# A change to a kernel

A Trainium2 kernel in Tile for eight cores. Each change is traced through the code before it is run; then its result is given, and at the end why.

## The inputs

From the reference program:

~~~python
D_MODEL = 1024
BATCH = 1
SEQ = 256
DEPTH = 2
HEAD_DIM = 64
A_HEADS = 8
A_KV_RANK = 128
IDX_HEADS = 4
IDX_DIM = 64
IDX_TOPK_MAX = 256
B_HEADS = 8
C_HEADS = 16
MOBA_BLOCK = 256
MOBA_TOPK = 3
Q_BLOCK = 128
D_FF = -(-8 * D_MODEL // (3 * 256)) * 256
DEEPNORM_ALPHA = (2 * DEPTH) ** 0.25
DEEPNORM_BETA = (8 * DEPTH) ** -0.25
EVEN_IN = A_HEADS * HEAD_DIM + A_KV_RANK + IDX_HEADS * IDX_DIM + IDX_DIM + IDX_HEADS + 3 * B_HEADS * HEAD_DIM
ODD_IN = 3 * C_HEADS * HEAD_DIM
NEG = -1e30
kernel_name = "hybrid_dsa_stickbreak_moba_deepnorm"
_drawn_inputs = setup_float32
def setup_float32(seed: int = 0) -> dict:
    key = jax.random.key(0)
    ks = jax.random.split(key, 16)
    n_even = (DEPTH + 1) // 2
    n_odd = DEPTH // 2
    f32 = jnp.float32
    nrm = lambda k, shp, s: jax.random.normal(k, shp, f32) * s
    return {
        "x": jax.random.normal(ks[0], (BATCH, SEQ, D_MODEL), f32),
        "even_w_in": nrm(ks[1], (n_even, D_MODEL, EVEN_IN), D_MODEL ** -0.5),
        "even_kv_norm": 1.0 + nrm(ks[2], (n_even, A_KV_RANK), 0.05),
        "even_w_uk": nrm(ks[3], (n_even, A_HEADS, HEAD_DIM, A_KV_RANK), A_KV_RANK ** -0.5),
        "even_w_uv": nrm(ks[4], (n_even, A_HEADS, A_KV_RANK, HEAD_DIM), A_KV_RANK ** -0.5),
        "even_w_out": nrm(ks[5], (n_even, D_MODEL, D_MODEL), D_MODEL ** -0.5 * DEEPNORM_BETA),
        "odd_w_in": nrm(ks[6], (n_odd, D_MODEL, ODD_IN), D_MODEL ** -0.5),
        "odd_w_out": nrm(ks[7], (n_odd, D_MODEL, D_MODEL), D_MODEL ** -0.5 * DEEPNORM_BETA),
        "ln_mix_g": 1.0 + nrm(ks[8], (DEPTH, D_MODEL), 0.05),
        "ln_mix_b": nrm(ks[9], (DEPTH, D_MODEL), 0.02),
        "ffn_gate": nrm(ks[10], (DEPTH, D_MODEL, D_FF), D_MODEL ** -0.5),
        "ffn_up": nrm(ks[11], (DEPTH, D_MODEL, D_FF), D_MODEL ** -0.5),
        "ffn_down": nrm(ks[12], (DEPTH, D_FF, D_MODEL), D_FF ** -0.5 * DEEPNORM_BETA),
        "ln_ffn_g": 1.0 + nrm(ks[13], (DEPTH, D_MODEL), 0.05),
        "ln_ffn_b": nrm(ks[14], (DEPTH, D_MODEL), 0.02),
    }
def setup_float32(seed=0):
    import zlib
    import numpy as np
    out = dict(_drawn_inputs(seed))
    spreads = {}
    factors = {'even_kv_norm': 8.0}
    for name, (base, spread) in spreads.items():
        noise = np.random.default_rng([zlib.crc32(name.encode()), seed]).standard_normal(out[name].shape)
        drawn = base * np.exp(spread * noise) if base else spread * noise
        out[name] = __import__('jax').numpy.asarray(drawn.astype(out[name].dtype))
    for name, factor in factors.items():
        out[name] = (out[name] * factor).astype(out[name].dtype)
    return out
def setup_inputs():
    return {k: jnp.asarray(v).astype(jnp.bfloat16) for k, v in setup_float32(0).items()}
~~~

## The kernel

This version passes the check below.

~~~python
import numpy as np
import ml_dtypes
import concourse.bass as bass
from concourse import mybir
AF = mybir.ActivationFunctionType
ALU = mybir.AluOpType
AX = mybir.AxisListType
BF = mybir.dt.bfloat16
F32 = mybir.dt.float32
NEG = -1e30
SELV = -3e38
ALPHA = 4 ** 0.25
ALL = ("core_a", "core_b", "hbm")
RG = [list(range(8))]
def input_shard_spec():
    return {
        "even_w_uk": (None, ALL, None, None),
        "even_w_uv": (None, ALL, None, None),
        "ffn_gate": (None, None, ALL),
        "ffn_up": (None, None, ALL),
    }
def _consts():
    bf = ml_dtypes.bfloat16
    q = np.arange(128)
    ident = np.eye(128, dtype=np.float32)
    causal = np.where(q[None, :] <= q[:, None], 0.0, NEG)
    strict = np.where(q[None, :] < q[:, None], 0.0, NEG)
    a_hi = np.float32(bf(ALPHA))
    a_lo = np.float32(bf(ALPHA - a_hi))
    shared = np.concatenate(
        [ident, causal, strict, np.full((128, 128), 1.0 / 1024), np.full((128, 128), 1.0 / 128),
         ident * a_hi, ident * a_lo], axis=1).astype(np.float32).astype(bf)
    aug = np.zeros((8, 2, 3 * 128 + 256), np.float32)
    for r in range(8):
        sl = [2.0 ** -(r + 1), 2.0 ** (-(2 * r + 1) / 2), 2.0 ** (-(2 * r + 2) / 2)]
        for i, s in enumerate(sl):
            hi = np.float32(bf(np.float32(s)))
            lo = np.float32(bf(np.float32(s) - hi))
            aug[r, 0, i * 128:(i + 1) * 128] = hi
            aug[r, 1, i * 128:(i + 1) * 128] = lo
        aug[r, :, 384:] = np.arange(256)
    aug = aug.astype(bf)
    cm = np.zeros((8, 32, 384), np.float32)
    cm[:, np.arange(128) % 32, 256 + np.arange(128)] = 1.0
    for r in range(8):
        qq = 16 * r + np.arange(32) % 16 + 128 * (np.arange(32) // 16)
        cm[r, :, 0:256] = np.where(np.arange(256)[None, :] <= qq[:, None], 0.0, NEG)
    lane = np.arange(128)
    d = np.zeros((128, 36), np.float32)
    d[lane, lane % 32] = 1.0
    d[lane, 32 + lane // 32] = 1.0
    return shared, aug, cm, d
def kernel(tc, ins, outs):
    nc = tc.nc
    V, A, G, T = nc.vector, nc.scalar, nc.gpsimd, nc.tensor
    shared_np, aug_np, cm_np, d_np = _consts()
    shared_d = nc.inline_tensor(shared_np, name="k_shared")
    aug_d = nc.inline_tensor(aug_np, name="k_aug")
    cm_d = nc.inline_tensor(cm_np, name="k_cm")
    d_d = nc.inline_tensor(d_np, name="k_delta")
    x, out = ins["x"], outs[0]
    win, wodd = ins["even_w_in"], ins["odd_w_in"]
    with tc.sbuf_pool(name="sb", bufs=1) as P, tc.psum_pool(name="ps", bufs=8) as PP:
        def ps(dt=F32):
            return PP.tile([128, 512 if dt == F32 else 1024], dt, name="psb", tag="ps")
        def sb(shape, dt, name, **kw):
            return P.tile(shape, dt, name=name, **kw)
        pid_s = nc.sync.partition_id()
        pid_a = nc.scalar.partition_id()
        cst = sb([128, 7 * 128], BF, "cst")
        nc.scalar.dma_start(out=cst[:], in_=shared_d[:, :])
        xo = sb([32, 1024], BF, "xo")
        nc.scalar.dma_start(out=xo[:], in_=x[0, bass.ds(pid_a * 32, 32), :])
        xq = sb([32, 1024], BF, "xq")
        for t in range(2):
            nc.scalar.dma_start(out=xq[16 * t:16 * t + 16, :], in_=x[0, bass.ds(pid_a * 16 + 128 * t, 16), :])
        xa = sb([128, 2, 1024], BF, "xa")
        xr = x[0].rearrange("(t p) f -> p t f", p=128)
        nc.sync.dma_start(out=xa[:], in_=xr)
        wi = sb([128, 8, 324], BF, "wi")
        winr = win[0].rearrange("(c p) f -> p c f", p=128)
        nc.sync.dma_start(out=wi[:], in_=winr[:, :, 640:964])
        dd = sb([128, 36], F32, "dd")
        nc.scalar.dma_start(out=dd[:], in_=d_d[:, :])
        cmt = sb([32, 384], F32, "cmt")
        nc.scalar.dma_start(out=cmt[:], in_=cm_d[bass.ds(pid_a, 1)].rearrange("a p f -> (a p) f"))
        aug = sb([2, 640], BF, "aug")
        nc.scalar.dma_start(out=aug[:], in_=aug_d[bass.ds(pid_a, 1)].rearrange("a p f -> (a p) f"))
        rows = sb([65, 128], BF, "rows")
        for i, nm in enumerate(("ln_mix_g", "ln_mix_b", "ln_ffn_g", "ln_ffn_b")):
            nc.scalar.dma_start(out=rows[16 * i:16 * i + 16, :], in_=ins[nm].rearrange("l (c p) -> (l c) p", p=128))
        nc.scalar.dma_start(out=rows[64:65, :], in_=ins["even_kv_norm"][:, :])
        wuk = sb([64, 128], BF, "wuk")
        nc.scalar.dma_start(out=wuk[:], in_=ins["even_w_uk"][0, 0])
        wuv = sb([128, 64], BF, "wuv")
        nc.scalar.dma_start(out=wuv[:], in_=ins["even_w_uv"][0, 0])
        wb = sb([128, 8, 4, 64], BF, "wb")
        for j, off in enumerate((964, 1476, 1988, 0)):
            nc.sync.dma_start(out=wb[:, :, j, :], in_=winr[:, :, bass.ds(pid_s * 64 + off, 64)])
        wc = sb([128, 8, 128], BF, "wc")
        nc.sync.dma_start(out=wc[:], in_=winr[:, :, 512:640])
        def load_wout(src, perm):
            w = sb([128, 8, 1024], BF, "wout", tag="wout")
            if perm:
                nc.sync.dma_start(out=w[0:64], in_=src[0:512, :].rearrange("(c p) f -> p c f", p=64))
                nc.sync.dma_start(out=w[64:128], in_=src[512:1024, :].rearrange("(c p) f -> p c f", p=64))
            else:
                sr = src.rearrange("(c p) f -> p c f", p=128)
                nc.sync.dma_start(out=w[:, 0:4], in_=sr[:, 0:4])
                nc.sync.dma_start(out=w[:, 4:8], in_=sr[:, 4:8])
            return w
        def load_gu(l):
            wg = sb([128, 8, 352], BF, "wg", tag="wg")
            wu = sb([128, 8, 352], BF, "wu", tag="wu")
            nc.sync.dma_start(out=wg[:], in_=ins["ffn_gate"][l].rearrange("(c p) f -> p c f", p=128))
            nc.sync.dma_start(out=wu[:], in_=ins["ffn_up"][l].rearrange("(c p) f -> p c f", p=128))
            return wg, wu
        def load_wd(l):
            w = [P.tile([128, 8, 1024], BF, name="wd%d_%d" % (l, k), tag="wd", bufs=4) for k in range(3)]
            src = ins["ffn_down"][l].rearrange("(r f) n -> f r n", r=8)
            for k in range(3):
                n = 128 if k < 2 else 96
                for g in range(2):
                    nc.sync.dma_start(out=w[k][0:n, 4 * g:4 * g + 4], in_=src[128 * k:128 * k + n, 4 * g:4 * g + 4, :])
            return w
        wout0 = load_wout(ins["even_w_out"][0], True)
        wg0, wu0 = load_gu(0)
        wd0 = load_wd(0)
        wo = sb([128, 8, 3, 128], BF, "wo")
        wor = wodd[0].rearrange("(c p) f -> p c f", p=128)
        for j in range(3):
            nc.sync.dma_start(out=wo[:, :, j, :], in_=wor[:, :, bass.ds(pid_s * 128 + 1024 * j, 128)])
        ident = cst[:, 0:128]
        causal = cst[:, 128:256]
        strict = cst[:, 256:384]
        o1024 = cst[:, 384:512]
        o128 = cst[:, 512:640]
        ahi = cst[:, 640:768]
        alo = cst[:, 768:896]
        neghalf = sb([128, 256], F32, "neghalf")
        G.memset(neghalf[:], -0.5)
        penr = [sb([128, 256], BF, "penr%d" % t) for t in range(2)]
        orv = [sb([128, 8, 32], BF, "orv%d" % l) for l in range(2)]
        hr = [sb([128, 8, 8, 32], BF, "hr%d" % l) for l in range(3)]
        fr = [[sb([128, 8, 32], BF, "fr%d_%d" % (l, k)) for k in range(3)] for l in range(2)]
        outr = sb([128, 8, 256], BF, "outr")
        shared = [t[:] for t in penr] + [t[:] for t in orv] + [t[:] for t in hr] + [t[:] for l in fr for t in l] + [outr[:]]
        with tc.collective(replica_groups=RG, shared_outs=shared, sems=14) as cc:
            sems = list(cc.sems)
            def bcast(dst, src, **kw):
                s = sems.pop(0)
                inc = cc.remote_dma_broadcast_einops(dst, src, remote_sem=s, **kw)
                dd_ = dst.to_physical() if isinstance(dst, bass.MultiPartitionAP) else dst
                cc.wait_inc(s, inc, acquire=[dd_])
            xoT = sb([128, 8, 32], BF, "xoT")
            pt = ps(BF)
            for c in range(8):
                T.transpose(pt[:, 32 * c:32 * c + 32], xo[:, 128 * c:128 * c + 128], ident[0:32, 0:32])
            A.copy(xoT[:].rearrange("p c t -> p (c t)"), pt[:, 0:256])
            xqT = sb([128, 8, 32], BF, "xqT")
            pt = ps(BF)
            for c in range(8):
                T.transpose(pt[:, 32 * c:32 * c + 32], xq[:, 128 * c:128 * c + 128], ident[0:32, 0:32])
            V.tensor_copy(xqT[:].rearrange("p c t -> p (c t)"), pt[:, 0:256])
            xT = sb([128, 8, 256], BF, "xT")
            for g in range(2):
                pt = ps(BF)
                for c in range(4):
                    for t in range(2):
                        T.transpose(pt[:, 256 * c + 128 * t:256 * c + 128 * t + 128],
                                    xa[:, t, 128 * (4 * g + c):128 * (4 * g + c) + 128], ident)
                dst = xT[:, 4 * g:4 * g + 4, :].rearrange("p c t -> p (c t)")
                V.tensor_copy(dst[:, 0:512], pt[:, 0:512])
                A.copy(dst[:, 512:1024], pt[:, 512:1024])
            pq = ps()
            for h in range(4):
                for c in range(8):
                    T.matmul(pq[0:64, 32 * h:32 * h + 32], lhsT=wi[:, c, 64 * h:64 * h + 64], rhs=xqT[:, c, :],
                             start=(c == 0), stop=(c == 7))
            qi = sb([64, 128], F32, "qi")
            V.tensor_copy(qi[:], pq[0:64, 0:128])
            pw = ps()
            for c in range(8):
                T.matmul(pw[0:32, 0:4], lhsT=xqT[:, c, :], rhs=wi[:, c, 320:324], start=(c == 0), stop=(c == 7))
            w4 = sb([32, 4], F32, "w4")
            V.tensor_copy(w4[:], pw[0:32, 0:4])
            T.matmul(pw[:, 8:12], lhsT=cmt[:, 256:384], rhs=w4[:], start=True, stop=True)
            wl4 = sb([128, 4], F32, "wl4")
            wl = sb([128, 1], F32, "wl")
            V.scalar_tensor_tensor(wl4[:], pw[:, 8:12], 1.0, dd[:, 32:36], ALU.mult, ALU.mult, accum_out=wl[:])
            pk = ps()
            for c in range(8):
                T.matmul(pk[0:64, 0:256], lhsT=wi[:, c, 256:320], rhs=xT[:, c, :], start=(c == 0), stop=(c == 7))
            ki = sb([64, 256], F32, "ki")
            V.tensor_copy(ki[:], pk[0:64, 0:256])
            pd = ps()
            T.matmul(pd[:, 0:256], lhsT=qi[:], rhs=ki[:], start=True, stop=True)
            rl = sb([128, 256], F32, "rl")
            V.tensor_scalar(rl[:], pd[:, 0:256], 0.0, wl[:], ALU.max, ALU.mult)
            pi = ps()
            T.matmul(pi[0:32, 0:256], lhsT=dd[:, 0:32], rhs=rl[:], start=True, stop=True)
            work = sb([32, 256], F32, "work")
            V.tensor_tensor(work[:], pi[0:32, 0:256], cmt[:, 0:256], ALU.add)
            m8 = sb([32, 8, 8], F32, "m8")
            for i in range(8):
                V.max(m8[:, i, :], work[:])
                V.match_replace(work[:], m8[:, i, :], work[:], SELV)
            pen = sb([32, 256], BF, "pen")
            V.tensor_scalar(pen[:], work[:], -2e38, NEG, ALU.is_gt, ALU.mult)
            for t in range(2):
                bcast(penr[t][:], pen[16 * t:16 * t + 16, :], repeat="R q k -> S (R q) k")
            pr = ps(BF)
            T.transpose(pr[:, 0:65], rows[:], ident[0:65, 0:65])
            lnv = sb([128, 65], F32, "lnv")
            A.copy(lnv[:], pr[:, 0:65])
            T.transpose(pr[:, 128:192], wuk[:], ident[0:64, 0:64])
            wukT = sb([128, 64], BF, "wukT")
            A.copy(wukT[:], pr[:, 128:192])
            qk2 = sb([128, 256], BF, "qk2")
            kb = sb([64, 256], BF, "kb")
            p1 = ps()
            for c in range(8):
                T.matmul(p1[0:64, 0:256], lhsT=wb[:, c, 0, :], rhs=xT[:, c, :], start=(c == 0), stop=(c == 7))
            qb = sb([64, 256], BF, "qb")
            A.activation(qb[:], p1[0:64, 0:256], AF.Copy, scale=0.125)
            p1 = ps()
            for c in range(8):
                T.matmul(p1[0:64, 0:256], lhsT=wb[:, c, 1, :], rhs=xT[:, c, :], start=(c == 0), stop=(c == 7))
            A.copy(kb[:], p1[0:64, 0:256])
            vb = sb([128, 2, 64], BF, "vb")
            pv = ps()
            for t in range(2):
                for c in range(8):
                    T.matmul(pv[:, 64 * t:64 * t + 64], lhsT=xT[:, c, 128 * t:128 * t + 128], rhs=wb[:, c, 2, :],
                             start=(c == 0), stop=(c == 7))
            A.copy(vb[:].rearrange("p t d -> p (t d)"), pv[:, 0:128])
            ost = sb([128, 256], BF, "ost")
            pT = [sb([128, 3, 128], BF, "pTs%d" % i) for i in range(2)]
            sticks = []
            for t in range(2):
                K = 128 * (t + 1)
                pz = ps()
                T.matmul(pz[:, 0:K], lhsT=qb[:, 128 * t:128 * t + 128], rhs=kb[:, 0:K], start=True, stop=False)
                T.matmul(pz[:, K - 128:K], lhsT=ident, rhs=strict, start=False, stop=True)
                u = sb([128, K], F32, "u%d" % t)
                A.activation(u[:], pz[:, 0:K], AF.Tanh, scale=0.5)
                G.tensor_scalar(u[:], u[:], -0.5, 0.5, ALU.mult, ALU.add)
                sc = sb([128, K + 1], F32, "sc%d" % t)
                G.memset(sc[:, K:K + 1], 1.0)
                V.tensor_tensor_scan(sc[:, 0:K][:, ::-1], u[:, ::-1], neghalf[:, 0:K], 1.0, ALU.mult, ALU.max)
                a = sb([128, K], BF, "a%d" % t)
                G.tensor_tensor(a[:], sc[:, 1:K + 1], sc[:, 0:K], ALU.subtract)
                sticks.append(a)
            def pv_out(ps_list, v_of, dst):
                pass
            pA = ps()
            for t in range(2):
                for j in range(t + 1):
                    T.matmul(pA[:, 128 * (t + j):128 * (t + j) + 128], lhsT=sticks[t][:, 128 * j:128 * j + 128], rhs=ident,
                             start=True, stop=True)
            A.copy(pT[0][:].rearrange("p a b -> p (a b)"), pA[:, 0:384])
            pO = ps()
            T.matmul(pO[64:128, 0:128], lhsT=vb[:, 0, :], rhs=pT[0][:, 0, :], start=True, stop=True)
            T.matmul(pO[64:128, 128:256], lhsT=vb[:, 0, :], rhs=pT[0][:, 1, :], start=True, stop=False)
            T.matmul(pO[64:128, 128:256], lhsT=vb[:, 1, :], rhs=pT[0][:, 2, :], start=False, stop=True)
            A.copy(ost[64:128, :], pO[64:128, 0:256])
            p1 = ps()
            for c in range(8):
                T.matmul(p1[0:64, 0:256], lhsT=wb[:, c, 3, :], rhs=xT[:, c, :], start=(c == 0), stop=(c == 7))
            qa = sb([64, 256], BF, "qa")
            A.activation(qa[:], p1[0:64, 0:256], AF.Copy, scale=0.125)
            pc = ps()
            for c in range(8):
                T.matmul(pc[:, 0:256], lhsT=wc[:, c, :], rhs=xT[:, c, :], start=(c == 0), stop=(c == 7))
            csq = sb([128, 256], BF, "csq")
            A.activation(csq[:], pc[:, 0:256], AF.Square)
            pss = ps()
            T.matmul(pss[:, 0:256], lhsT=o128, rhs=csq[:], start=True, stop=True)
            cv = sb([128, 256], F32, "cv")
            A.activation(cv[:], pss[:, 0:256], AF.Copy, bias=1e-6)
            crs = sb([128, 256], F32, "crs")
            G.tensor_tensor(crs[:], cv[:], neghalf[:], ALU.pow)
            ckv = sb([128, 256], BF, "ckv")
            V.scalar_tensor_tensor(ckv[:], pc[:, 0:256], lnv[:, 64:65], crs[:], ALU.mult, ALU.mult)
            pke = ps()
            T.matmul(pke[0:64, 0:256], lhsT=wukT[:], rhs=ckv[:], start=True, stop=True)
            ke = sb([64, 256], BF, "ke")
            A.copy(ke[:], pke[0:64, 0:256])
            ve = sb([128, 2, 64], BF, "ve")
            for t in range(2):
                T.matmul(pke[:, 256 + 64 * t:320 + 64 * t], lhsT=ckv[:, 128 * t:128 * t + 128], rhs=wuv[:], start=True, stop=True)
            A.copy(ve[:].rearrange("p t d -> p (t d)"), pke[:, 256:384])
            def softmax_head(qT, kT, si, v_of, pT, pO, po0, extra=None, nm=""):
                lo = ps()
                diags, ps_ = [], []
                lgs = []
                for t in range(2):
                    K = 128 * (t + 1)
                    lg = ps()
                    T.matmul(lg[:, 0:K], lhsT=qT[:, 128 * t:128 * t + 128], rhs=kT[:, 0:K], start=True, stop=False)
                    T.matmul(lg[:, 0:K], lhsT=aug[:, 128 * si:128 * si + 128], rhs=aug[:, 384:384 + K], start=False, stop=False)
                    T.matmul(lg[:, K - 128:K], lhsT=ident, rhs=causal, start=False, stop=(extra is None))
                    lgs.append(lg)
                for t in range(2):
                    K = 128 * (t + 1)
                    lg = lgs[t]
                    if extra is not None:
                        T.matmul(lg[:, 0:K], lhsT=ident, rhs=extra[t][:, 0:K], start=False, stop=True)
                    nm_ = sb([128, 4], F32, "nm%s%d" % (nm, t))
                    V.tensor_reduce(nm_[:, 0:1], lg[:, 0:K], AX.X, ALU.max, negate=True)
                    p = sb([128, K], BF, "p%s%d" % (nm, t))
                    A.activation(p[:], lg[:, 0:K], AF.Exp, bias=nm_[:, 0:1], accum_out=nm_[:, 1:2])
                    V.reciprocal(nm_[:, 2:3], nm_[:, 1:2])
                    dg = sb([128, 128], BF, "dg%s%d" % (nm, t))
                    V.tensor_scalar(dg[:], ident, nm_[:, 2:3], None, ALU.mult)
                    for j in range(t + 1):
                        T.matmul(lo[:, 128 * (t + j):128 * (t + j) + 128], lhsT=p[:, 128 * j:128 * j + 128], rhs=dg[:],
                                 start=True, stop=True)
                    if t == 0:
                        A.copy(pT[:, 0, :], lo[:, 0:128])
                        T.matmul(pO[po0:po0 + 64, 0:128], lhsT=v_of(0), rhs=pT[:, 0, :], start=True, stop=True)
                    else:
                        V.tensor_copy(pT[:, 1:3, :].rearrange("p a b -> p (a b)"), lo[:, 128:384])
                        T.matmul(pO[po0:po0 + 64, 128:256], lhsT=v_of(0), rhs=pT[:, 1, :], start=True, stop=False)
                        T.matmul(pO[po0:po0 + 64, 128:256], lhsT=v_of(1), rhs=pT[:, 2, :], start=False, stop=True)
            pO = ps()
            softmax_head(qa, ke, 0, lambda t: ve[:, t, :], pT[1], pO, 0, extra=penr, nm="a")
            A.copy(ost[0:64, :], pO[0:64, 0:256])
            bcast(orv[0][:], ost[:].rearrange("p (s t) -> p s t", s=8), rearrange="R p S t -> S p R t")
            def layer_norm(py, gi, dst, nm):
                yy = sb([128, 8, 2, 32], BF, "yy" + nm)
                pyv = py[:, 0:256].rearrange("p (c t) -> p c t", c=8)
                A.activation(yy[:, :, 1, :], pyv, AF.Square)
                V.tensor_copy(yy[:, :, 0, :], pyv)
                st = ps()
                for c in range(8):
                    T.matmul(st[:, 0:64], lhsT=o1024, rhs=yy[:, c].rearrange("p a t -> p (a t)"), start=(c == 0), stop=(c == 7))
                mu = sb([128, 4, 32], F32, "mu" + nm)
                A.copy(mu[:, 0, :], st[:, 0:32])
                A.activation(mu[:, 1, :], st[:, 0:32], AF.Square)
                V.scalar_tensor_tensor(mu[:, 2, :], st[:, 32:64], 1e-5, mu[:, 1, :], ALU.add, ALU.subtract)
                G.tensor_tensor(mu[:, 3, :], mu[:, 2, :], neghalf[:, 0:32], ALU.pow)
                xm = sb([128, 8, 32], F32, "xm" + nm)
                V.tensor_tensor(xm[:], pyv, mu[:, 0:1, :].broadcast_to([128, 8, 32]), ALU.subtract)
                V.tensor_tensor(xm[:], xm[:], lnv[:, gi:gi + 8].unsqueeze(2).broadcast_to([128, 8, 32]), ALU.mult)
                V.tensor_tensor(xm[:], xm[:], mu[:, 3:4, :].broadcast_to([128, 8, 32]), ALU.mult)
                V.tensor_tensor(dst, xm[:], lnv[:, gi + 16:gi + 24].unsqueeze(2).broadcast_to([128, 8, 32]), ALU.add)
            def residual(py, hT):
                hf = hT.rearrange("p c t -> p (c t)")
                T.matmul(py[:, 0:256], lhsT=ahi, rhs=hf, start=True, stop=False, skip_group_check=True)
                T.matmul(py[:, 0:256], lhsT=alo, rhs=hf, start=False, stop=False, skip_group_check=True)
            def out_proj(hT, o8, w):
                py = ps()
                residual(py, hT)
                for r in range(8):
                    for c in range(8):
                        T.matmul(py[:, 32 * c:32 * c + 32], lhsT=w[:, r, 128 * c:128 * c + 128], rhs=o8[:, r, :],
                                 start=False, stop=(r == 7), skip_group_check=True)
                return py
            def ffn(l, hall, hT, wg, wu, wd):
                py = ps()
                residual(py, hT)
                for k in range(3):
                    n = 128 if k < 2 else 96
                    pg = ps()
                    for (w, o) in ((wg, 0), (wu, 256)):
                        for c in range(8):
                            T.matmul(pg[0:n, o:o + 256], lhsT=w[:, c, 128 * k:128 * k + n], rhs=hall[:, :, c, :],
                                     start=(c == 0), stop=(c == 7))
                    sg = sb([128, 256], F32, "sg%d" % k)
                    A.activation(sg[0:n, :], pg[0:n, 0:256], AF.Silu)
                    hid = sb([128, 8, 32], BF, "hid%d_%d" % (l, k))
                    V.tensor_tensor(hid[0:n].rearrange("p s t -> p (s t)"), pg[0:n, 256:512], sg[0:n, :], ALU.mult)
                    bcast(fr[l][k][0:n], hid[0:n], rearrange="R p S t -> S p R t")
                for k in range(3):
                    n = 128 if k < 2 else 96
                    for r in range(8):
                        for c in range(8):
                            T.matmul(py[:, 32 * c:32 * c + 32], lhsT=wd[k][0:n, r, 128 * c:128 * c + 128], rhs=fr[l][k][0:n, r, :],
                                     start=False, stop=(k == 2 and r == 7), skip_group_check=True)
                return py
            hT = [sb([128, 8, 32], BF, "hT%d" % i) for i in range(4)]
            py = out_proj(xoT[:], orv[0], wout0)
            layer_norm(py, 0, hT[0][:], "0")
            bcast(hr[0][:], hT[0][:], repeat="R p c t -> S p R c t")
            wout1 = load_wout(ins["odd_w_out"][0], False)
            py = ffn(0, hr[0], hT[0][:], wg0, wu0, wd0)
            wg1, wu1 = load_gu(1)
            wd1 = load_wd(1)
            layer_norm(py, 32, hT[1][:], "1")
            bcast(hr[1][:], hT[1][:], repeat="R p c t -> S p R c t")
            qT = sb([128, 256], BF, "qT1")
            kT = sb([128, 256], BF, "kT1")
            v1 = sb([128, 2, 128], BF, "v1")
            pq = ps()
            for c in range(8):
                T.matmul(pq[:, 0:256], lhsT=wo[:, c, 0, :], rhs=hr[1][:, :, c, :], start=(c == 0), stop=(c == 7))
            A.activation(qT[:], pq[:, 0:256], AF.Copy, scale=0.125)
            pk = ps()
            for c in range(8):
                T.matmul(pk[:, 0:256], lhsT=wo[:, c, 1, :], rhs=hr[1][:, :, c, :], start=(c == 0), stop=(c == 7))
            V.tensor_copy(kT[:], pk[:, 0:256])
            pv = ps()
            for c in range(8):
                T.matmul(pv[:, 0:256], lhsT=wo[:, c, 2, :], rhs=hr[1][:, :, c, :], start=(c == 0), stop=(c == 7))
            vT = sb([128, 256], BF, "vT1")
            A.copy(vT[:], pv[:, 0:256])
            pv = ps(BF)
            for t in range(2):
                T.transpose(pv[:, 128 * t:128 * t + 128], vT[:, 128 * t:128 * t + 128], ident)
            A.copy(v1[:].rearrange("p t d -> p (t d)"), pv[:, 0:256])
            ost1 = sb([128, 256], BF, "ost1")
            for h in range(2):
                pO = ps()
                softmax_head(qT[64 * h:64 * h + 64], kT[64 * h:64 * h + 64], 1 + h,
                             lambda t: v1[:, t, 64 * h:64 * h + 64], pT[h], pO, 64 * h, nm="m%d" % h)
                A.copy(ost1[64 * h:64 * h + 64, :], pO[64 * h:64 * h + 64, 0:256])
            bcast(orv[1][:], ost1[:].rearrange("p (s t) -> p s t", s=8), rearrange="R p S t -> S p R t")
            py = out_proj(hT[1][:], orv[1], wout1)
            layer_norm(py, 8, hT[2][:], "2")
            bcast(hr[2][:], hT[2][:], repeat="R p c t -> S p R c t")
            py = ffn(1, hr[2], hT[2][:], wg1, wu1, wd1)
            layer_norm(py, 40, hT[3][:], "3")
            po = ps(BF)
            for c in range(8):
                T.transpose(po[0:32, 128 * c:128 * c + 128], hT[3][:, c, :], ident)
            of = sb([32, 1024], BF, "of")
            A.copy(of[:, 0:512], po[0:32, 0:512])
            V.tensor_copy(of[:, 512:1024], po[0:32, 512:1024])
            bcast(outr[:], of[:], repeat="R p (b f) -> S (b p) R f", sizes={"b": 4})
            ov = out[0].rearrange("(r p) (b f) -> b p r f", p=32, b=4)
            for b in range(4):
                eng = (nc.sync, nc.scalar)[b % 2]
                eng.dma_start(out=ov[b], in_=outr[32 * b:32 * b + 32])
~~~

## The check

Each version is built for the chip and then run in the instruction-level simulator with its race detector on. The run must end, and the outputs must be finite and agree with the reference within bounds. A version can fail by a data race, a semaphore race, a deadlock, NaN or inf, wrong values, a read of memory that it has not written, or a refusal by the build. The simulator fills memory that was never written with NaN and refuses most reads of bytes that still belong to an earlier tile. Tile gives a tile its slot at its first write; tiles of one tag take their slots in the order in which the code first writes them, while other ready work may be reordered; a deadlock over slots is found when the kernel is built.

## Change 1, to the kernel above

~~~diff
--- before.py
+++ after.py
@@ -68,24 +68,25 @@
         pid_s = nc.sync.partition_id()
         pid_a = nc.scalar.partition_id()
         cst = sb([128, 7 * 128], BF, "cst")
-        nc.scalar.dma_start(out=cst[:], in_=shared_d[:, :])
-        xo = sb([32, 1024], BF, "xo")
-        nc.scalar.dma_start(out=xo[:], in_=x[0, bass.ds(pid_a * 32, 32), :])
+        nc.scalar.dma_start(out=cst[:, 0:128], in_=shared_d[:, 0:128])
         xq = sb([32, 1024], BF, "xq")
         for t in range(2):
             nc.scalar.dma_start(out=xq[16 * t:16 * t + 16, :], in_=x[0, bass.ds(pid_a * 16 + 128 * t, 16), :])
+        wi = sb([128, 8, 324], BF, "wi")
+        winr = win[0].rearrange("(c p) f -> p c f", p=128)
         xa = sb([128, 2, 1024], BF, "xa")
         xr = x[0].rearrange("(t p) f -> p t f", p=128)
         nc.sync.dma_start(out=xa[:], in_=xr)
-        wi = sb([128, 8, 324], BF, "wi")
-        winr = win[0].rearrange("(c p) f -> p c f", p=128)
         nc.sync.dma_start(out=wi[:], in_=winr[:, :, 640:964])
         dd = sb([128, 36], F32, "dd")
         nc.scalar.dma_start(out=dd[:], in_=d_d[:, :])
         cmt = sb([32, 384], F32, "cmt")
         nc.scalar.dma_start(out=cmt[:], in_=cm_d[bass.ds(pid_a, 1)].rearrange("a p f -> (a p) f"))
+        nc.scalar.dma_start(out=cst[:, 128:896], in_=shared_d[:, 128:896])
         aug = sb([2, 640], BF, "aug")
         nc.scalar.dma_start(out=aug[:], in_=aug_d[bass.ds(pid_a, 1)].rearrange("a p f -> (a p) f"))
+        xo = sb([32, 1024], BF, "xo")
+        nc.scalar.dma_start(out=xo[:], in_=x[0, bass.ds(pid_a * 32, 32), :])
         rows = sb([65, 128], BF, "rows")
         for i, nm in enumerate(("ln_mix_g", "ln_mix_b", "ln_ffn_g", "ln_ffn_b")):
             nc.scalar.dma_start(out=rows[16 * i:16 * i + 16, :], in_=ins[nm].rearrange("l (c p) -> (l c) p", p=128))
@@ -99,6 +100,11 @@
             nc.sync.dma_start(out=wb[:, :, j, :], in_=winr[:, :, bass.ds(pid_s * 64 + off, 64)])
         wc = sb([128, 8, 128], BF, "wc")
         nc.sync.dma_start(out=wc[:], in_=winr[:, :, 512:640])
+        def gate(d, on):
+            if on is not None:
+                tc.add_manual_dep(d.ins, on.ins.name, mybir.DependencyInfo(mybir.DependencyClass.Sync, mybir.DependencyReason.DATA), reason="gate")
+        def after(a, b):
+            tc.add_manual_dep(a.ins, b.ins.name, mybir.DependencyInfo(mybir.DependencyClass.NoSync, mybir.DependencyReason.DATA), reason="order")
         def load_wout(src, perm):
             w = sb([128, 8, 1024], BF, "wout", tag="wout")
             if perm:
@@ -115,21 +121,22 @@
             nc.sync.dma_start(out=wg[:], in_=ins["ffn_gate"][l].rearrange("(c p) f -> p c f", p=128))
             nc.sync.dma_start(out=wu[:], in_=ins["ffn_up"][l].rearrange("(c p) f -> p c f", p=128))
             return wg, wu
-        def load_wd(l):
-            w = [P.tile([128, 8, 1024], BF, name="wd%d_%d" % (l, k), tag="wd", bufs=4) for k in range(3)]
+        def alloc_wd(l):
+            return [P.tile([128, 8, 1024], BF, name="wd%d_%d" % (l, k), tag="wd", bufs=4) for k in range(3)]
+        def load_wd(w, l, k, r0, r1, on=None):
             src = ins["ffn_down"][l].rearrange("(r f) n -> f r n", r=8)
-            for k in range(3):
-                n = 128 if k < 2 else 96
-                for g in range(2):
-                    nc.sync.dma_start(out=w[k][0:n, 4 * g:4 * g + 4], in_=src[128 * k:128 * k + n, 4 * g:4 * g + 4, :])
-            return w
+            n = 128 if k < 2 else 96
+            gate(nc.sync.dma_start(out=w[k][0:n, r0:r1], in_=src[128 * k:128 * k + n, r0:r1, :]), on)
+        def load_wo(on=None):
+            wo = sb([128, 8, 3, 128], BF, "wo")
+            wor = wodd[0].rearrange("(c p) f -> p c f", p=128)
+            for j in range(3):
+                gate(nc.sync.dma_start(out=wo[:, :, j, :], in_=wor[:, :, bass.ds(pid_s * 128 + 1024 * j, 128)]), on)
+            return wo
         wout0 = load_wout(ins["even_w_out"][0], True)
         wg0, wu0 = load_gu(0)
-        wd0 = load_wd(0)
-        wo = sb([128, 8, 3, 128], BF, "wo")
-        wor = wodd[0].rearrange("(c p) f -> p c f", p=128)
-        for j in range(3):
-            nc.sync.dma_start(out=wo[:, :, j, :], in_=wor[:, :, bass.ds(pid_s * 128 + 1024 * j, 128)])
+        wd0 = alloc_wd(0)
+        load_wd(wd0, 0, 0, 0, 4)
         ident = cst[:, 0:128]
         causal = cst[:, 128:256]
         strict = cst[:, 256:384]
@@ -137,6 +144,8 @@
         o128 = cst[:, 512:640]
         ahi = cst[:, 640:768]
         alo = cst[:, 768:896]
+        eps6 = sb([128, 1], F32, "eps6")
+        G.memset(eps6[:], 1e-6)
         neghalf = sb([128, 256], F32, "neghalf")
         G.memset(neghalf[:], -0.5)
         penr = [sb([128, 256], BF, "penr%d" % t) for t in range(2)]
@@ -277,9 +286,9 @@
             pss = ps()
             T.matmul(pss[:, 0:256], lhsT=o128, rhs=csq[:], start=True, stop=True)
             cv = sb([128, 256], F32, "cv")
-            A.activation(cv[:], pss[:, 0:256], AF.Copy, bias=1e-6)
+            A.activation(cv[:], pss[:, 0:256], AF.Sqrt, bias=eps6[:])
             crs = sb([128, 256], F32, "crs")
-            G.tensor_tensor(crs[:], cv[:], neghalf[:], ALU.pow)
+            V.reciprocal(crs[:], cv[:])
             ckv = sb([128, 256], BF, "ckv")
             V.scalar_tensor_tensor(ckv[:], pc[:, 0:256], lnv[:, 64:65], crs[:], ALU.mult, ALU.mult)
             pke = ps()
@@ -307,7 +316,7 @@
                     if extra is not None:
                         T.matmul(lg[:, 0:K], lhsT=ident, rhs=extra[t][:, 0:K], start=False, stop=True)
                     nm_ = sb([128, 4], F32, "nm%s%d" % (nm, t))
-                    V.tensor_reduce(nm_[:, 0:1], lg[:, 0:K], AX.X, ALU.max, negate=True)
+                    mx = V.tensor_reduce(nm_[:, 0:1], lg[:, 0:K], AX.X, ALU.max, negate=True)
                     p = sb([128, K], BF, "p%s%d" % (nm, t))
                     A.activation(p[:], lg[:, 0:K], AF.Exp, bias=nm_[:, 0:1], accum_out=nm_[:, 1:2])
                     V.reciprocal(nm_[:, 2:3], nm_[:, 1:2])
@@ -323,28 +332,33 @@
                         V.tensor_copy(pT[:, 1:3, :].rearrange("p a b -> p (a b)"), lo[:, 128:384])
                         T.matmul(pO[po0:po0 + 64, 128:256], lhsT=v_of(0), rhs=pT[:, 1, :], start=True, stop=False)
                         T.matmul(pO[po0:po0 + 64, 128:256], lhsT=v_of(1), rhs=pT[:, 2, :], start=False, stop=True)
+                return mx
             pO = ps()
-            softmax_head(qa, ke, 0, lambda t: ve[:, t, :], pT[1], pO, 0, extra=penr, nm="a")
+            mx = softmax_head(qa, ke, 0, lambda t: ve[:, t, :], pT[1], pO, 0, extra=penr, nm="a")
             A.copy(ost[0:64, :], pO[0:64, 0:256])
             bcast(orv[0][:], ost[:].rearrange("p (s t) -> p s t", s=8), rearrange="R p S t -> S p R t")
             def layer_norm(py, gi, dst, nm):
-                yy = sb([128, 8, 2, 32], BF, "yy" + nm)
+                y1 = sb([128, 8, 32], BF, "y1" + nm)
+                y2 = sb([128, 8, 32], BF, "y2" + nm)
                 pyv = py[:, 0:256].rearrange("p (c t) -> p c t", c=8)
-                A.activation(yy[:, :, 1, :], pyv, AF.Square)
-                V.tensor_copy(yy[:, :, 0, :], pyv)
+                sq_i = A.activation(y2[:], pyv, AF.Square)
+                V.tensor_copy(y1[:], pyv)
                 st = ps()
                 for c in range(8):
-                    T.matmul(st[:, 0:64], lhsT=o1024, rhs=yy[:, c].rearrange("p a t -> p (a t)"), start=(c == 0), stop=(c == 7))
-                mu = sb([128, 4, 32], F32, "mu" + nm)
+                    T.matmul(st[:, 0:32], lhsT=o1024, rhs=y1[:, c, :], start=(c == 0), stop=(c == 7))
+                for c in range(8):
+                    T.matmul(st[:, 32:64], lhsT=o1024, rhs=y2[:, c, :], start=(c == 0), stop=(c == 7))
+                mu = sb([128, 5, 32], F32, "mu" + nm)
                 A.copy(mu[:, 0, :], st[:, 0:32])
                 A.activation(mu[:, 1, :], st[:, 0:32], AF.Square)
                 V.scalar_tensor_tensor(mu[:, 2, :], st[:, 32:64], 1e-5, mu[:, 1, :], ALU.add, ALU.subtract)
-                G.tensor_tensor(mu[:, 3, :], mu[:, 2, :], neghalf[:, 0:32], ALU.pow)
+                A.activation(mu[:, 4, :], mu[:, 2, :], AF.Sqrt)
+                V.reciprocal(mu[:, 3, :], mu[:, 4, :])
                 xm = sb([128, 8, 32], F32, "xm" + nm)
                 V.tensor_tensor(xm[:], pyv, mu[:, 0:1, :].broadcast_to([128, 8, 32]), ALU.subtract)
                 V.tensor_tensor(xm[:], xm[:], lnv[:, gi:gi + 8].unsqueeze(2).broadcast_to([128, 8, 32]), ALU.mult)
                 V.tensor_tensor(xm[:], xm[:], mu[:, 3:4, :].broadcast_to([128, 8, 32]), ALU.mult)
-                V.tensor_tensor(dst, xm[:], lnv[:, gi + 16:gi + 24].unsqueeze(2).broadcast_to([128, 8, 32]), ALU.add)
+                return sq_i, V.tensor_tensor(dst, xm[:], lnv[:, gi + 16:gi + 24].unsqueeze(2).broadcast_to([128, 8, 32]), ALU.add)
             def residual(py, hT):
                 hf = hT.rearrange("p c t -> p (c t)")
                 T.matmul(py[:, 0:256], lhsT=ahi, rhs=hf, start=True, stop=False, skip_group_check=True)
@@ -360,13 +374,16 @@
             def ffn(l, hall, hT, wg, wu, wd):
                 py = ps()
                 residual(py, hT)
+                gi_ = []
                 for k in range(3):
                     n = 128 if k < 2 else 96
                     pg = ps()
                     for (w, o) in ((wg, 0), (wu, 256)):
                         for c in range(8):
-                            T.matmul(pg[0:n, o:o + 256], lhsT=w[:, c, 128 * k:128 * k + n], rhs=hall[:, :, c, :],
+                            mm = T.matmul(pg[0:n, o:o + 256], lhsT=w[:, c, 128 * k:128 * k + n], rhs=hall[:, :, c, :],
                                      start=(c == 0), stop=(c == 7))
+                            if c == 0 and o == 0:
+                                gi_.append(mm)
                     sg = sb([128, 256], F32, "sg%d" % k)
                     A.activation(sg[0:n, :], pg[0:n, 0:256], AF.Silu)
                     hid = sb([128, 8, 32], BF, "hid%d_%d" % (l, k))
@@ -378,17 +395,29 @@
                         for c in range(8):
                             T.matmul(py[:, 32 * c:32 * c + 32], lhsT=wd[k][0:n, r, 128 * c:128 * c + 128], rhs=fr[l][k][0:n, r, :],
                                      start=False, stop=(k == 2 and r == 7), skip_group_check=True)
-                return py
+                return py, gi_
             hT = [sb([128, 8, 32], BF, "hT%d" % i) for i in range(4)]
+            load_wd(wd0, 0, 0, 4, 8, mx)
             py = out_proj(xoT[:], orv[0], wout0)
-            layer_norm(py, 0, hT[0][:], "0")
+            sq_i, h_i = layer_norm(py, 0, hT[0][:], "0")
+            load_wd(wd0, 0, 1, 0, 2, sq_i)
             bcast(hr[0][:], hT[0][:], repeat="R p c t -> S p R c t")
+            A.preload_act_table(AF.Silu)
+            py, g_i = ffn(0, hr[0], hT[0][:], wg0, wu0, wd0)
+            load_wd(wd0, 0, 1, 2, 8, g_i[0])
+            load_wd(wd0, 0, 2, 0, 4, g_i[0])
+            load_wd(wd0, 0, 2, 4, 8, g_i[1])
+            wo = load_wo(g_i[2])
+            A.preload_act_table(AF.Sqrt)
+            sq_i, h_i = layer_norm(py, 32, hT[1][:], "1")
+            A.preload_act_table(AF.Exp)
+            bcast(hr[1][:], hT[1][:], repeat="R p c t -> S p R c t")
             wout1 = load_wout(ins["odd_w_out"][0], False)
-            py = ffn(0, hr[0], hT[0][:], wg0, wu0, wd0)
             wg1, wu1 = load_gu(1)
-            wd1 = load_wd(1)
-            layer_norm(py, 32, hT[1][:], "1")
-            bcast(hr[1][:], hT[1][:], repeat="R p c t -> S p R c t")
+            wd1 = alloc_wd(1)
+            for k in range(3):
+                load_wd(wd1, 1, k, 0, 4)
+                load_wd(wd1, 1, k, 4, 8)
             qT = sb([128, 256], BF, "qT1")
             kT = sb([128, 256], BF, "kT1")
             v1 = sb([128, 2, 128], BF, "v1")
@@ -419,7 +448,7 @@
             py = out_proj(hT[1][:], orv[1], wout1)
             layer_norm(py, 8, hT[2][:], "2")
             bcast(hr[2][:], hT[2][:], repeat="R p c t -> S p R c t")
-            py = ffn(1, hr[2], hT[2][:], wg1, wu1, wd1)
+            py, _ = ffn(1, hr[2], hT[2][:], wg1, wu1, wd1)
             layer_norm(py, 40, hT[3][:], "3")
             po = ps(BF)
             for c in range(8):
~~~

### Trace

1. Hunks in order.
   - Constants: `cst` is loaded in two pieces, columns 0:128 and 128:896; the `xo` load moves later; `wi` is declared earlier.
   - Helpers: `gate` and `after` are added.
   - `load_wd` is split into `alloc_wd` (three tiles, tag "wd", `bufs=4`) and `load_wd(w, l, k, r0, r1, on)`. `load_wo` becomes a function. Up front only `load_wd(wd0, 0, 0, 0, 4)` remains.
   - `eps6` [128,1] F32 is added.
   - kv norm: `pow` becomes Sqrt plus `V.reciprocal`.
   - `softmax_head` returns `mx`.
   - `layer_norm`: `yy` is split into `y1` and `y2`, `mu` grows to 5 rows, Sqrt plus reciprocal replace `pow`, and instructions are returned.
   - `ffn` returns `gi_`.
   - Main body: `wd0` pieces, `wo` and the layer-1 weights are loaded at new places; activation tables are preloaded.
   - Last hunk: `py, _ = ffn(1, ...)`.

2. `cst` in two pieces. The pieces 0:128 and 128:896 cover all 7*128 = 896 columns without overlap. The first reader is the transpose with `ident[0:32, 0:32]`, inside the first piece. `causal`, `strict`, `o128`, `ahi` and `alo` lie in 128:896, and their readers come after the second DMA in the code. `xo` is still written before `T.transpose(pt[...], xo[...])`. `winr` is defined before its use by `wi`, `wb` and `wc`. Every byte here has a writer ahead of its reader.

3. kv norm. Are the new operands legal? `A.activation(cv[:], pss[:, 0:256], AF.Sqrt, bias=eps6[:])` has a PSUM input and a [128,1] SBUF bias, written by `G.memset(eps6[:], 1e-6)`. The value is sqrt(ms + 1e-6), and `V.reciprocal(crs[:], cv[:])` yields the same quantity as the old power of -0.5. The mean of squares is non-negative, so the root is of a positive number. The Trainium skill's ScalarE page prefers a Sqrt together with a VectorE reciprocal over the Rsqrt function, and this matches it.

4. `layer_norm`. `y1` and `y2` are [128, 8, 32], written whole by `V.tensor_copy` and the Square. Two groups share bank `st`: columns 0:32 run c = 0..7 to completion, then columns 32:64 start. Does the second `start=True` damage the first sum? The PSUM page of the Trainium skill says that the flag clears bits over the bank and leaves data; the first group has already finished, so no later add depends on its bits. Means in 0:32 stay, squares land in 32:64. Rows 0, 1, 2, 4 and 3 of `mu` are each written before being read. Growth is 128 bytes a call before padding, plus `eps6`; `yy` of 1024 bytes becomes two of 512. Space is not a concern.

5. `gate` on `mx`. `load_wd(wd0, 0, 0, 4, 8, mx)` stands before `out_proj`, and `mx` is the reduce at t = 1 in the head "a". That reduce waits on nothing loaded by this DMA, so no cycle arises. `wd0[0]` then has r 0:4 and 4:8, complete for all eight r before `ffn(0, ...)`.

6. `wd0[1]` and `wd0[2]`. Which writes stand before `ffn(0)` in the code? After `layer_norm(py, 0, ...)` there is `load_wd(wd0, 0, 1, 0, 2, sq_i)`, so `wd0[1]` has r = 0 and 1 only. `wd0[2]` has no write at all. Then `py, g_i = ffn(0, hr[0], hT[0][:], wg0, wu0, wd0)` is called. Only on its return come `load_wd(wd0, 0, 1, 2, 8, g_i[0])`, `load_wd(wd0, 0, 2, 0, 4, g_i[0])` and `load_wd(wd0, 0, 2, 4, 8, g_i[1])`.

7. Run `ffn(0)` by hand. The gate/up loop runs k = 0, 1, 2 with n = 128, 128, 96, appending three matmuls to `gi_`. Then the second loop, still inside the call, traces `lhsT=wd[k][0:n, r, 128 * c:128 * c + 128]`.
   - k = 0, r = 0..7: written by the two loads of `wd0[0]`.
   - k = 1, r = 0, 1: written. At k = 1, r = 2, c = 0 the matmul reads `wd0[1][0:128, 2, 0:128]`, for which no write has been traced.
   - k = 1, r = 7: the same.
   - k = 2, r = 0..7: all reads of `wd0[2][0:96, ...]`, a tile with no write and hence no slot yet.

8. Can the gates put the loads ahead of the reads? Dependencies are derived as each instruction is traced, from the access history. The reading matmul finds no earlier writer of those bytes and gets no read-after-write edge. The later DMA finds an earlier reader and is put behind it as write-after-read. `gate` adds only an edge between the DMA and the first gate matmul of a given k; it does not tie the down matmuls to the DMA. The loads therefore land after the reads. The intent to load during the gate phase is not what the trace order expresses.

9. Consequence. For k = 1, r = 2..7 the stationary operand is bytes of a slot never written, and for k = 2 bytes of a tile that has no slot at the time of the read. `wd0` is the first user of its tag, so no valid earlier weights happen to be there. How the builder treats the slotless `wd0[2]` is not shown in the printed lines; it could also refuse the read or be unable to schedule it. If a run gets there, NaN fill would flow into `py` and on through `hT[1]`, but the unwritten read comes before it.

10. Remaining places. `load_wo(g_i[2])` precedes the layer-1 matmuls on `wo` in the code. `wout1`, `wg1` and `wu1` are loaded after `ffn(0)` and before their readers; each single slot was used by `wout0`, `wg0`, `wu0`, whose last reads are already traced. `wd1` is filled before `ffn(1)`: for k = 0..2, r 0:4 and 4:8. In first-write order the "wd" tag gives `wd0[0]`, `wd0[1]`, `wd0[2]`, `wd1[0]`, and then reuse; those waits are on reads in `ffn(0)` and on the late `wd0` loads, which stand earlier. Whether `A.preload_act_table` exists with this signature is not shown.

11. Weighing. The moved loads of `wd0[1]` r 2..7 and of all `wd0[2]` follow their only layer-0 readers, on every schedule. Nothing else found is certain. The forecast is a failure by a read of memory not yet written, at the k = 1, r = 2 and k = 2 matmuls of `ffn(0)`; a NaN report or a stop in the build are the lesser alternatives.

Verdict before the run: it reads memory that it has not written, or goes out of bounds (chance of passing: 3 in 100).

### Result

The version read memory that it had not written, or went out of bounds.

~~~text
concourse.bass_interp.WorkerFailure: Worker process crashed during simulation: 1 (exit code 1), 2 (exit code 1), 3 (exit code 1), 5 (exit code 1), 6 (exit code 1), 7 (exit code 1), 8 (exit code 1)
Worker 1 raised RuntimeError: Attempt to read data for sbuf tensor wd0_1_147 (id: 23) accessed memory that's uninitialized
(The other workers' errors are in this exception's `raised`, and on stderr.)
~~~

## Trying a fix

Steps 6 to 8 found it. The message's `wd0_1_147` is `wd0[1]`, unwritten from r = 2 when `ffn(0)` reads it; id 23 and worker 1 are labels. The same slip in `wd0[2]` is mended. The gated loads must be traced before the down loop.

~~~diff
--- before.py
+++ after.py
@@ -372,5 +372,5 @@
                                  start=False, stop=(r == 7), skip_group_check=True)
                 return py
-            def ffn(l, hall, hT, wg, wu, wd):
+            def ffn(l, hall, hT, wg, wu, wd, mid=None):
                 py = ps()
                 residual(py, hT)
@@ -390,4 +390,6 @@
                     V.tensor_tensor(hid[0:n].rearrange("p s t -> p (s t)"), pg[0:n, 256:512], sg[0:n, :], ALU.mult)
                     bcast(fr[l][k][0:n], hid[0:n], rearrange="R p S t -> S p R t")
+                if mid is not None:
+                    mid(gi_)
                 for k in range(3):
                     n = 128 if k < 2 else 96
@@ -404,8 +406,9 @@
             bcast(hr[0][:], hT[0][:], repeat="R p c t -> S p R c t")
             A.preload_act_table(AF.Silu)
-            py, g_i = ffn(0, hr[0], hT[0][:], wg0, wu0, wd0)
-            load_wd(wd0, 0, 1, 2, 8, g_i[0])
-            load_wd(wd0, 0, 2, 0, 4, g_i[0])
-            load_wd(wd0, 0, 2, 4, 8, g_i[1])
+            def rest_wd0(g):
+                load_wd(wd0, 0, 1, 2, 8, g[0])
+                load_wd(wd0, 0, 2, 0, 4, g[0])
+                load_wd(wd0, 0, 2, 4, 8, g[1])
+            py, g_i = ffn(0, hr[0], hT[0][:], wg0, wu0, wd0, rest_wd0)
             wo = load_wo(g_i[2])
             A.preload_act_table(AF.Sqrt)
~~~

All eight r of the three `wd0` tiles are now written before the down matmuls are traced, so each read waits for its load. The gates name earlier matmuls that need none of these loads, so no cycle arises. The first-write order and the four "wd" slots stay the same, and no space is added. A fault hidden so far, such as in the two groups of `st` or the table preloads, is the remaining risk; it looks small. Chance of passing: 88 in 100.

The patched version passed the check.

The run confirms that the three calls, traced between the gate/up loop and the down loop, are enough for the check; the patched version was not run on a chip. The patch cures the fault: the down matmuls now wait for the loads, and the gates on `g[0]` and `g[1]` remain. It gives up no part of the change and adds only those needed waits. The calls could also stand inside the gate/up loop, after each `gi_.append(mm)`.

## Why change 1 failed

The rule that decides the case is that Tile draws dependencies from the access history in trace order: a read waits only for writes traced before it, and a write traced later waits for the read. It comes from the language's tracking. Before the change, `wd0 = load_wd(0)` wrote all three tiles ahead of the call. A chip would be harmed: the matmuls would multiply by whatever SBUF held (not run).

The trace in hindsight. The forecast was right, by the right cause. Steps 6 to 8 decided it, and they hold. The result settles step 9's doubt in part: the build accepted the slotless `wd0[2]`, and the run stopped at `wd0[1]`. Step 10's doubt about `A.preload_act_table` is settled too, since a program was built and the patched version keeps the calls and passes. The `wd0[2]` reads are the same fault, removed by the same callback. How the slotless tile was placed remains unseen.

To carry over. When a load is split and moved so that it can be gated on an instruction a helper returns, check whether that helper also traces the load's reader; a load traced after its reader becomes a write that waits for the read.
